# A change to a kernel

A Trainium2 kernel in Tile. Each change is traced through the code before it is run; then its result is given, and at the end why.

## The inputs

From the reference program:

~~~python
D_MODEL = 1024
BATCH = 1
SEQ = 1024
DEPTH = 1
CHUNK = 64
EPS = 1e-6
N_MOD = 6
D_HGRN = 512
D_S5 = 256
D_LRU = 256
D_MIX = D_HGRN + D_S5 + D_LRU
HGRN_HEADS = 4
HGRN_DK = D_HGRN // HGRN_HEADS
S5_GROUP = 16
S5_GROUPS = D_S5 // S5_GROUP
S5_STATE = 64
S5_DT_MIN = 0.001
S5_DT_MAX = 0.1
LRU_BLOCKS = 4
LRU_BLOCK = D_LRU // LRU_BLOCKS
CONV_W = 4
LRU_C = 8.0
PEER_HEADS = 8
N_KEYS = 128
N_EXPERTS = N_KEYS * N_KEYS
PEER_DQ = 256
PEER_TOPK = 16
PEER_BLOCK = 128
IN_COLS = 4 * D_HGRN + D_S5 + 2 * D_LRU
IN_SPLITS = (D_HGRN, 2 * D_HGRN, 3 * D_HGRN, 4 * D_HGRN, 4 * D_HGRN + D_S5, 4 * D_HGRN + D_S5 + D_LRU)
kernel_name = 'hybrid_hgrn2_s5_rglru_peer_adaln'
~~~

The reference program's inputs, by name, type and shape:

~~~text
x: float32 [1, 1024, 1024]
c: float32 [1, 1024]
w_mod: float32 [1, 1024, 6144]
b_mod: float32 [1, 6144]
g_mix: float32 [1, 1024]
w_in: float32 [1, 1024, 2816]
hgrn_lb_logits: float32 [1, 512]
s5_a_re: float32 [1, 16, 64]
s5_a_im: float32 [1, 16, 64]
s5_b_re: float32 [1, 16, 64, 16]
s5_b_im: float32 [1, 16, 64, 16]
s5_c_re: float32 [1, 16, 16, 64]
s5_c_im: float32 [1, 16, 16, 64]
s5_log_dt: float32 [1, 16]
s5_d: float32 [1, 256]
s5_w_glu: float32 [1, 256, 256]
s5_b_glu: float32 [1, 256]
lru_conv_w: float32 [1, 4, 256]
lru_conv_b: float32 [1, 256]
lru_w_a: float32 [1, 4, 64, 64]
lru_b_a: float32 [1, 256]
lru_w_x: float32 [1, 4, 64, 64]
lru_b_x: float32 [1, 256]
lru_lambda: float32 [1, 256]
g_branch: float32 [1, 1024]
w_out: float32 [1, 1024, 1024]
g_ffn: float32 [1, 1024]
peer_w_q: float32 [1, 1024, 2048]
peer_sub_keys: float32 [1, 2, 128, 128]
peer_u: float32 [1, 16384, 1024]
peer_v: float32 [1, 16384, 1024]
g_final: float32 [1024]
~~~

## The kernel

This version passes the check below. Parts that the changes do not touch are left out, as marked.

~~~python
from contextlib import ExitStack
from itertools import chain
import math
import concourse.bass as bass
import concourse.tile as tile
from concourse import mybir
from concourse._compat import with_exitstack
from concourse.masks import make_identity
F32 = mybir.dt.float32
I32 = mybir.dt.int32
U32 = mybir.dt.uint32
U8 = mybir.dt.uint8
F32R = mybir.dt.float32r
AF = mybir.ActivationFunctionType
OP = mybir.AluOpType
AX = mybir.AxisListType
SEQ = 1024
DM = 1024
KT = DM // 128
EPS = 1e-6
BLOCKS = [1, 1, 2, 2, 2]
NTILE = SEQ // 128
DSET = [2, 3, 4, 5]
ND = len(DSET) * 128
TBM = 256
GT = 16
GA = 8
AGB = 3
SB = 4
OB = 6
GK = 2
PS = 3
PH = 1
SG = 4
WB = 6
NQ = 4
UB = 3
UHB = 4
UB = 3
RB = 5
EB = 3
V_DVE = [4, 5, 0, 0, 0, 0, 8, 8]
PLAN = [("F", 0), ("P", 0, None), ("F", 1), ("F", 2), ("F", 3), ("F", 4), ("P", 1, 0), ("P", None, 1), ("D",),
        ("P", 6, None), ("P", 7, 6), ("P", None, 7), ("E",)]
NH = 4
HP = 8
TOPK = 16
NS = HP * TOPK
NK = 128
CANDS = [(a, TOPK // (a + 1)) for a in range(TOPK)]
NCAND = sum(n for _, n in CANDS)
NEG = -3.0e38
COL_Q, COL_F, COL_I, COL_G, COL_U, COL_X, COL_Z = 0, 512, 1024, 1536, 2048, 2304, 2560
VECS = [("c", 8), ("b_mod", 48), ("g_mix", 8), ("g_branch", 8), ("g_ffn", 8), ("hgrn_lb_logits", 4),
# ... lines 55 to 57 left out
def trunk(ctx, tc, x, c, w_mod, b_mod, g_mix, w_in, hgrn_lb_logits, s5_a_re, s5_a_im, s5_b_re, s5_b_im,
# ... lines 59 to 62 left out
    V, S, G, P_, D = nc.vector, nc.scalar, nc.gpsimd, nc.tensor, nc.sync
# ... lines 64 to 69 left out
    keep = ctx.enter_context(tc.tile_pool(name="keep", bufs=1))
    pk_ = ctx.enter_context(tc.tile_pool(name="pk", bufs=2))
    rp = ctx.enter_context(tc.tile_pool(name="rp", bufs=RB))
    rctx, fctx = ExitStack(), ExitStack()
    rows_ = [rp]
    sm = rctx.enter_context(tc.tile_pool(name="sm", bufs=2))
    ps = fctx.enter_context(tc.tile_pool(name="ps", bufs=PS, space=bass.MemoryType.PSUM))
    pg_ = fctx.enter_context(tc.tile_pool(name="pg", bufs=GK, space=bass.MemoryType.PSUM))
    ph = fctx.enter_context(tc.tile_pool(name="ph", bufs=PH, space=bass.MemoryType.PSUM))
    pa = fctx.enter_context(tc.tile_pool(name="pa", bufs=1, space=bass.MemoryType.PSUM))
    const = fctx.enter_context(tc.tile_pool(name="const", bufs=1))
    wp = fctx.enter_context(tc.tile_pool(name="wp", bufs=3))
    hp_ = fctx.enter_context(tc.tile_pool(name="hp", bufs=2))
    pp = fctx.enter_context(tc.tile_pool(name="pp", bufs=1))
    t2 = fctx.enter_context(tc.tile_pool(name="t2", bufs=2))
    gp = fctx.enter_context(tc.tile_pool(name="gp", bufs=1))
    sfp = fctx.enter_context(tc.tile_pool(name="sf", bufs=2))
    def bank():
        return ps.tile([128, 512], F32, name="bank")
    def T4():
        return t2.tile([128, 1024], F32, name="s5", bufs=SB)
    def T2():
        return t2.tile([128, 512], F32, name="t2")
    def TS():
        return T4()[:, 0:512]
    def tile_n(pool, name, shape, n, **kw):
        return pool.tile([128] + shape[:-1] + [TBM], F32, name=name, **kw)[(slice(None),) * len(shape) + (slice(0, n),)]
    def mm(o, l, r, st, sp):
        P_.matmul(o, l, r, start=st, stop=sp)
    ident = keep.tile([128, 128], F32, name="ident")
    make_identity(nc, ident)
    ones = const.tile([128, 128], F32, name="ones")
    V.memset(ones, 1.0)
    epsc = keep.tile([128, 1], F32, name="epsc")
    V.memset(epsc, EPS)
    iof = keep.tile([128, 128], F32, name="iof")
    G.iota(iof, [[1, 128]], base=0, channel_multiplier=0, allow_small_or_imprecise_dtypes=True)
    rows = TS()[:, 0:128]
    V.memset(rows, 0.0)
    col = {}
    r0 = 0
    for nm, n in VECS:
# ... lines 112 to 114 left out
        elif nm in ("s5_a_re", "s5_a_im"):
            ap = ap[0].rearrange("(k two) s -> k (two s)", two=2)
        else:
            ap = ap.rearrange("o (k p) -> (o k) p", p=128)
        S.dma_start(out=rows[r0:r0 + n], in_=ap)
        col[nm] = r0
        r0 += n
    cols = const.tile([128, 128], F32, name="cols")
    b0 = bank()
    P_.transpose(b0[:, 0:128], rows, ident)
    V.tensor_copy(cols, b0[:, 0:128])
    def cv(nm, i=0, n=None):
        a = col[nm] + i
        return cols[:, a:a + (1 if n is None else n)]
    cond = const.tile([128, KT], F32, name="cond")
    S.activation(cond, cv("c", 0, 8), AF.Silu)
    mod = const.tile([128, 48], F32, name="mod")
    def load_w(w, c0):
        t = wp.tile([128, KT, 128], F32, name="w")
        D.dma_start(out=t, in_=w[:, c0:c0 + 128].rearrange("(k p) n -> p k n", p=128))
        return t
    def load_w2(w, k0, c0):
        t = wp.tile([128, 2, 512], F32, name="w")
        D.dma_start(out=t, in_=w[k0 * 128:(k0 + 2) * 128, c0:c0 + 512].rearrange("(k p) n -> p k n", p=128))
        return t
    def mod_rows(a):
        pm = bank()
        for k0 in range(0, KT, 2):
            w = load_w2(w_mod, k0, a * 128)
            for k in range(2):
                mm(pm, cond[:, k0 + k:k0 + k + 1].to_broadcast([128, 128]), w[:, k], k0 + k == 0, k0 + k == KT - 1)
        return pm
    def mod_cols(a):
        pm = mod_rows(a)
        for i in range(4):
            jk = TS()[:, 0:128]
            V.scalar_tensor_tensor(jk, pm[:, i * 128:i * 128 + 128], 1.0, ident, op0=OP.mult, op1=OP.mult,
                                   accum_out=mod[:, a + i:a + i + 1])
        V.tensor_tensor(mod[:, a:a + 4], mod[:, a:a + 4], cv("b_mod", a, 4), OP.add)
    for a in (0, 4, 8, 12):
        mod_cols(a)
    gmod = const.tile([128, KT], F32, name="gmod")
    V.scalar_tensor_tensor(gmod, mod[:, 8:16], 1.0, cv("g_mix", 0, 8), op0=OP.add, op1=OP.mult)
    def load_x(t):
        xt = T4()
        D.dma_start(out=xt, in_=x[t * 128:(t + 1) * 128])
        return xt
    def rstd_rows(ss, n, p=""):
        sm_ = pk_ if p else sfp
        r = sm_.tile([128, 1], F32, name=p + "rs")
        S.activation(r, ss, AF.Sqrt, bias=epsc, scale=1.0 / n)
        r2 = sm_.tile([128, 1], F32, name=p + "rs2")
        V.reciprocal(r2, r)
        return r2
    def rstd_newton(ss, n):
        nw = pk_.tile([128, 3], F32, name="nw")
        a, y, t = [nw[:, i:i + 1] for i in range(3)]
        V.tensor_scalar(a, ss, 1.0 / n, EPS, op0=OP.mult, op1=OP.add)
        V.tensor_single_scalar(t.bitcast(I32), a.bitcast(I32), 1, OP.arith_shift_right)
        V.tensor_scalar(y.bitcast(I32), t.bitcast(I32), -1.0, float(0x5F3759DF), op0=OP.mult, op1=OP.add)
        for _ in range(4):
            V.scalar_tensor_tensor(t, y, a, y, op0=OP.mult, op1=OP.mult)
            V.tensor_scalar(t, t, -0.5, 1.5, op0=OP.mult, op1=OP.add)
            V.tensor_tensor(y, y, t, OP.mult)
        return y
    def sumsq(xt, scr, p=""):
        ss = (pk_ if p else sfp).tile([128, 1], F32, name=p + "ss")
        S.activation(scr, xt, AF.Square, accum_out=ss)
        return ss
    it_ = TS()[:, 0:128].bitcast(I32)
    G.iota(it_, [[1, 128]], base=0, channel_multiplier=0)
    is_ = TS()[:, 0:128].bitcast(I32)
    G.iota(is_, [[0, 128]], base=0, channel_multiplier=1)
# ... lines 188 to 194 left out
    V.scalar_tensor_tensor(xm, xf, 1.0, sf, op0=OP.add, op1=OP.mult)
    masks = const.tile([128, 8, 128], U8, name="masks")
# ... lines 197 to 202 left out
    lbt = const.tile([128, 4, 4], F32, name="lbt")
# ... lines 204 to 208 left out
    lb = const.tile([128, 4], F32, name="lb")
    V.tensor_tensor(lb, lbt[:, 3], lbt[:, 3], OP.subtract)
    lb1 = const.tile([128, 4], F32, name="lb1")
    V.tensor_scalar(lb1, lb, -1.0, 1.0, op0=OP.mult, op1=OP.add)
    bd = const.tile([128, 4, 128], F32, name="bd")
# ... lines 214 to 218 left out
    sp = const.tile([128, 8, 2], F32, name="sp")
# ... lines 220 to 233 left out
    spp = const.tile([128, 2], F32, name="spp")
    spn = const.tile([128, 2], F32, name="spn")
    V.tensor_scalar(spp, sp[:, 7], 8.0, None, op0=OP.mult)
    V.tensor_scalar(spn, sp[:, 7], -8.0, None, op0=OP.mult)
    CW = [6.28125, 0.0019350051879882812, 3.0199159819567e-07]
    MAGIC = 12582912.0
    PI = 3.1415925
    def reduce_angle(a, n, tmp):
        V.tensor_scalar(tmp, a, 1.0 / (2.0 * math.pi), MAGIC, op0=OP.mult, op1=OP.add)
        V.tensor_scalar(tmp, tmp, MAGIC, None, op0=OP.subtract)
        for k in CW:
            V.scalar_tensor_tensor(a, tmp, -k, a, op0=OP.mult, op1=OP.add)
        V.tensor_scalar(a, a, PI, -PI, op0=OP.min, op1=OP.max)
    halfpi = const.tile([128, 1], F32, name="halfpi")
    V.memset(halfpi, math.pi / 2)
    def sincos(s_out, c_out, a, tmp):
        S.activation(s_out, a, AF.Sin)
        S.activation(tmp, a, AF.Abs)
        S.activation(c_out, tmp, AF.Sin, bias=halfpi, scale=-1.0)
    ld = const.tile([8, 2], F32, name="ld")
    S.dma_start(out=ld, in_=s5_log_dt.rearrange("o (k two) -> (o k) two", two=2))
# ... lines 255 to 258 left out
    z5 = const.tile([128, 16, 8], F32, name="z5")
# ... lines 260 to 274 left out
    V.tensor_scalar(nr, abr, 1.0, None, op0=OP.subtract)
# ... lines 276 to 286 left out
        S.dma_start(out=t, in_=a[0].rearrange("(k two) s c -> (two s) k c", two=2))
    bT = const.tile([128, 2, 8, 128], F32, name="bT")
# ... lines 289 to 307 left out
    cT = const.tile([128, 3, 2, 128], F32, name="cT")
# ... lines 309 to 320 left out
    dec = const.tile([128, 8, 128], F32, name="dec")
# ... lines 322 to 324 left out
    G.iota(tau, [[1, 128]], base=1, channel_multiplier=0, allow_small_or_imprecise_dtypes=True)
    rotc = const.tile([128, 8, 128], F32, name="rotc")
    rots = const.tile([128, 8, 128], F32, name="rots")
    for half in range(2):
# ... lines 329 to 335 left out
    wglu = const.tile([128, 2, 256], F32, name="wglu")
    S.dma_start(out=wglu, in_=s5_w_glu[0].rearrange("(k p) n -> p k n", p=128))
    skT = const.tile([128, 2, 128], F32, name="skT")
    sk = TS()[:, 0:256].rearrange("p (a d) -> p a d", a=2)
    S.dma_start(out=sk, in_=peer_sub_keys[0].rearrange("a k d -> k a d"))
# ... lines 341 to 344 left out
    io50 = sm.tile([128, NCAND], F32, name="io50")
    G.iota(io50, [[1, NCAND]], base=0, channel_multiplier=0, allow_small_or_imprecise_dtypes=True)
    state = const.tile([128, NH, 128], F32, name="state")
    V.memset(state, 0.0)
    s5s = const.tile([128, 2, 8], F32, name="s5s")
    V.memset(s5s, 0.0)
    xc_tail = const.tile([128, 2, 3], F32, name="xc_tail")
    V.memset(xc_tail, 0.0)
    lru_h = const.tile([128, 2], F32, name="lru_h")
    V.memset(lru_h, 0.0)
    bcast = {}
    x1d = tc.dram_tile([SEQ, DM], F32, name="x1d")
    h2r = tc.dram_tile([SEQ, DM], F32, name="h2r")
    h2d = tc.dram_tile([128, KT, ND], F32, name="h2d")
    gd = tc.dram_tile([ND // GT, 128, NK, GT], F32, name="gd")
    gff = const.tile([128, KT], F32, name="gff")
    def bc_row(nm, a):
        t = (keep if nm == "gt2" else const).tile([128, DM], F32, name=nm)
        for half in range(2):
            hs = slice(half * 512, half * 512 + 512)
            c0 = a * 128 + half * 512
            br = T2()
            D.dma_start(out=br, in_=b_mod[:, c0:c0 + 512].to_broadcast([128, 512]))
            V.tensor_tensor(t[:, hs], mod_rows(a + 4 * half), br, OP.add)
        bcast[nm] = t
    def late_mod():
        bc_row("gt1", 16)
        for a in (24, 28, 32, 36):
            mod_cols(a)
        V.scalar_tensor_tensor(gff, mod[:, 32:40], 1.0, cv("g_ffn", 0, 8), op0=OP.add, op1=OP.mult)
    def branch_norm(y, ks, n):
        TB = y[0].shape[-1]
        sq = [None] * len(ks)
        pb = bank()
        for i, k in enumerate(ks):
            s_ = TS()[:, 0:TB]
            S.activation(s_, y[k], AF.Square)
            mm(pb[:, 0:TB], ones, s_, i == 0, i == len(ks) - 1)
        r = TS()[:, 0:TB]
        S.activation(r, pb[:, 0:TB], AF.Sqrt, bias=epsc, scale=1.0 / n)
        V.reciprocal(r, r)
        for k in ks:
            V.scalar_tensor_tensor(y[k], y[k], cv("g_branch", k), r, op0=OP.mult, op1=OP.mult)
    def norm_T(xt, hT, j, sc_, sh_):
        xn = T4()
        r = rstd_rows(sumsq(xt, xn), DM)
        S.activation(xn, xt, AF.Copy, scale=r)
        for half in range(2):
            bk = bank()
            for k in range(4):
                kk = 4 * half + k
                P_.transpose(bk[:, k * 128:k * 128 + 128], xn[:, kk * 128:kk * 128 + 128], ident)
            for k in range(4):
                kk = 4 * half + k
                S.activation(hT[:, kk, j * 128:j * 128 + 128], bk[:, k * 128:k * 128 + 128], AF.Identity,
                             bias=sh_[:, kk:kk + 1], scale=sc_[:, kk:kk + 1])
    def front(t0, NT):
        TB = 128 * NT
        hT = tile_n(hp_, "hT", [KT, TB], TB)
        for j in range(NT):
            norm_T(load_x(t0 + j), hT, j, gmod, mod[:, 0:8])
        def proj(c0):
            w = load_w(w_in, c0)
            bk = bank()
            for k in range(KT):
                mm(bk[:, 0:TB], w[:, k], hT[:, k], k == 0, k == KT - 1)
            return bk[:, 0:TB]
        f = tile_n(pp, "f", [NH, TB], TB)
        q = tile_n(pp, "q", [NH, TB], TB)
        kk_ = tile_n(pp, "kk_", [NH, TB], TB)
        v = pp.tile([128, TBM // 128, 512], F32, name="v")
        u = tile_n(pp, "u", [2, TB], TB)
        xc = pp.tile([128, 2, TBM + 3], F32, name="xc")[:, :, 0:TB + 3]
# ... lines 418 to 420 left out
        for h in range(NH):
            S.activation(f[:, h], f[:, h], AF.Identity, bias=lb[:, h:h + 1], scale=lb1[:, h:h + 1])
        S.activation(kk_, f, AF.Identity, bias=ones[:, 0:1], scale=-1.0)
        for h in range(NH):
            S.activation(q[:, h], proj(COL_Q + 128 * h), AF.Silu)
        vb = [bank() for _ in range(NT)]
        for k0 in range(0, KT, 2):
            w = load_w2(w_in, k0, COL_I)
            for j in range(NT):
                for k in range(2):
                    mm(vb[j], hT[:, k0 + k, j * 128:j * 128 + 128], w[:, k], k0 + k == 0, k0 + k == KT - 1)
        for j in range(NT):
            S.copy(v[:, j], vb[j])
        V.tensor_copy(xc[:, :, 0:3], xc_tail)
# ... lines 435 to 441 left out
        E_ = G if t0 > 0 else V
        def s5_parts():
            ys = tile_n(t2, "ys", [2, TB], TB, bufs=1)
            for cc in range(NT):
                cs_ = slice(cc * 128, cc * 128 + 128)
                for qg in range(2):
                    yield
                    kq = slice(4 * qg, 4 * qg + 4)
                    w = T4().rearrange("p (r k t) -> p r k t", r=2, k=4)
                    x_ = T4().rearrange("p (r k t) -> p r k t", r=2, k=4)
                    pb = [bank().rearrange("p (k t) -> p k t", k=4) for _ in range(2)]
                    for j in range(4):
                        for ri in range(2):
                            mm(pb[ri][:, j], bT[:, ri, 4 * qg + j], u[:, qg, cs_], True, True)
                    rc = rotc[:, kq].unsqueeze(1).to_broadcast([128, 2, 4, 128])
                    rs = rots[:, kq].unsqueeze(1).to_broadcast([128, 2, 4, 128])
# ... lines 458 to 479 left out
                    V.scalar_tensor_tensor(ys[:, qg, cs_], u[:, qg, cs_], cv("s5_d", qg), py[:, 0:128],
                                           op0=OP.mult, op1=OP.add)
            yield
            S.activation(ys, ys, AF.Gelu_apprx_tanh)
            for qo in range(2):
                pg = bank()
                for qi in range(2):
                    mm(pg[:, 0:TB], wglu[:, qi, qo * 128:qo * 128 + 128], ys[:, qi], qi == 0, qi == 1)
                S.activation(u[:, qo], pg[:, 0:TB], AF.Sigmoid, bias=cv("s5_b_glu", qo))
            V.tensor_tensor(u, u, ys, OP.mult)
        def lru_parts():
# ... lines 491 to 494 left out
            for i in range(2):
                V.tensor_scalar(xv[:, i], xc[:, i, 0:TB], cv("lru_conv_w", i), cv("lru_conv_b", i),
                                op0=OP.mult, op1=OP.add)
                for w in range(1, 4):
                    V.scalar_tensor_tensor(xv[:, i], xc[:, i, w:w + TB], cv("lru_conv_w", 2 * w + i), xv[:, i],
                                           op0=OP.mult, op1=OP.add)
            yield
            for i in range(2):
                pg = bank()
                mm(pg[:, 0:TB], bd[:, i], xv[:, i], True, True)
                mm(pg[:, TB:2 * TB], bd[:, 2 + i], xv[:, i], True, True)
                S.activation(ga[:, i], pg[:, 0:TB], AF.Sigmoid, bias=cv("lru_b_a", i))
                S.activation(gi[:, i], pg[:, TB:2 * TB], AF.Sigmoid, bias=cv("lru_b_x", i))
            for i in range(2):
                S.activation(aw[:, i], ga[:, i], AF.Tanh, scale=spp[:, i:i + 1])
                S.activation(ga[:, i], ga[:, i], AF.Exp, scale=spn[:, i:i + 1])
            yield
            V.tensor_tensor(gi, gi, xv, OP.mult)
            S.activation(xv, ga, AF.Square)
# ... lines 514 to 519 left out
            V.tensor_tensor(zg, xv, zg, OP.mult)
            yield
        yh = f
        cks = [slice(cc * 128, cc * 128 + 128) for cc in range(NT)]
        scT = []
        for cc in range(NT):
            sc_ = t2.tile([128, NH, 128], F32, name="scT", bufs=2)
            G.memset(sc_, 0.0)
            scT.append(sc_)
        def level(m):
            for cc in range(NT):
                pk = ph.tile([128, NH, 128], F32, name="pk")
                for h in range(NH):
                    mm(pk[:, h], kk_[:, h, cks[cc]], q[:, h, cks[cc]], True, True)
                V.copy_predicated(scT[cc], masks[:, m].unsqueeze(1).to_broadcast([128, NH, 128]), pk)
        parts = chain(lru_parts(), s5_parts())
        level(0)
        next(parts, None)
        V.tensor_tensor(q, q, f, OP.mult)
        pr = f
        for m in range(7):
            level(m + 1)
            next(parts, None)
            bs = 1 << m
            n = TB // (2 * bs)
            qv = q.rearrange("p h (n e b) -> p h n e b", e=2, b=bs)[:, :, :, 1]
            kv = kk_.rearrange("p h (n e b) -> p h n e b", e=2, b=bs)[:, :, :, 0]
            prv = pr.rearrange("p h (n e) -> p h n e", e=2)
            prn = sfp.tile([128, NH, TBM // (2 * bs)], F32, name=f"pr{m}", bufs=1)[:, :, 0:n]
            if bs == 1:
                qv, kv = qv[:, :, :, 0], kv[:, :, :, 0]
                V.tensor_tensor(qv, qv, prv[:, :, :, 0], OP.mult)
                V.tensor_tensor(kv, kv, prv[:, :, :, 1], OP.mult)
            else:
                V.tensor_tensor(qv, qv, prv[:, :, :, 0].unsqueeze(3).to_broadcast([128, NH, n, bs]), OP.mult)
                V.tensor_tensor(kv, kv, prv[:, :, :, 1].unsqueeze(3).to_broadcast([128, NH, n, bs]), OP.mult)
            V.tensor_tensor(prn, prv[:, :, :, 0], prv[:, :, :, 1], OP.mult)
            pr = prn
        for cc in range(NT):
            cs_ = cks[cc]
            po = bank()
            for h in range(NH):
                hs = slice(h * 128, h * 128 + 128)
                mm(po[:, hs], v[:, cc, hs], scT[cc][:, h], True, False)
                mm(po[:, hs], state[:, h], q[:, h, cs_], False, True)
            pt = bank()
            for h in range(NH):
                P_.transpose(pt[:, h * 128:h * 128 + 128], kk_[:, h, cs_], ident)
            kt = T2()
            S.copy(kt, pt)
            pst = bank()
            for h in range(NH):
                hs = slice(h * 128, h * 128 + 128)
                mm(pst[:, hs], kt[:, hs], v[:, cc, hs], True, True)
            for h in range(NH):
                V.scalar_tensor_tensor(state[:, h], state[:, h], pr[:, h, cc:cc + 1], pst[:, h * 128:h * 128 + 128],
# ... lines 576 to 579 left out
            S.copy(o_, po)
            pn = bank()
            mm(pn, ones, sq, True, True)
            rn = T2()
            S.activation(rn, pn, AF.Sqrt, bias=epsc, scale=1.0 / 128)
            V.reciprocal(rn, rn)
            V.tensor_tensor(yh[:, :, cs_], o_.rearrange("p (h t) -> p h t", h=NH),
                            rn.rearrange("p (h t) -> p h t", h=NH), OP.mult)
        for _ in parts:
            pass
        g = tile_n(pp, "q", [NH, TB], TB)
        for h in range(NH):
            S.activation(g[:, h], proj(COL_G + 128 * h), AF.Silu)
        V.tensor_tensor(yh, yh, g, OP.mult)
        y = [yh[:, h] for h in range(NH)] + [u[:, i] for i in range(2)] + [zg[:, i] for i in range(2)]
        if t0 == 0:
            late_mod()
        branch_norm(y, [0, 1, 2, 3], 512)
        branch_norm(y, [4, 5], 256)
        branch_norm(y, [6, 7], 256)
        xts = [load_x(t0 + j) for j in range(NT)]
        for half in range(2):
            po = [bank() for _ in range(NT)]
            for k0 in range(0, KT, 2):
                w = load_w2(w_out, k0, half * 512)
                for j in range(NT):
                    for k in range(2):
                        mm(po[j], y[k0 + k][:, j * 128:j * 128 + 128], w[:, k], k0 + k == 0, k0 + k == KT - 1)
            hs = slice(half * 512, half * 512 + 512)
            for j in range(NT):
                t = T2()
                V.tensor_tensor(t, po[j], bcast["gt1"][:, hs], OP.mult)
                V.tensor_tensor(xts[j][:, hs], xts[j][:, hs], t, OP.add)
        h2s = []
        h2T = tile_n(hp_, "hT", [KT, TB], TB)
        for j in range(NT):
            D.dma_start(out=x1d[(t0 + j) * 128:(t0 + j + 1) * 128], in_=xts[j])
            norm_T(xts[j], h2T, j, gff, mod[:, 24:32])
            if t0 + j in DSET:
                tk = DSET.index(t0 + j) * 128
                D.dma_start(out=h2d[:, :, tk:tk + 128], in_=h2T[:, :, j * 128:j * 128 + 128])
                h2s.append(None)
                continue
            h2 = T4()
            for half in range(2):
                bk = bank()
                for k in range(4):
                    kk = 4 * half + k
                    P_.transpose(bk[:, k * 128:k * 128 + 128], h2T[:, kk, j * 128:j * 128 + 128], ident)
                S.copy(h2[:, half * 512:half * 512 + 512], bk)
            D.dma_start(out=h2r[(t0 + j) * 128:(t0 + j + 1) * 128], in_=h2)
            h2s.append(None)
        vals = [sm.tile([128, 16, TOPK], F32, name="vals", bufs=2) for _ in range(NT)]
        inds = [sm.tile([128, 16, TOPK], U32, name="inds", bufs=2) for _ in range(NT)]
        for hpi in range(2 * HP):
            w = load_w(w_q, hpi * 128)
            bk = bank()
            for k in range(KT):
                mm(bk[:, 0:TB], w[:, k], h2T[:, k], k == 0, k == KT - 1)
            qT = t2.tile([128, TBM], F32, name="qT", bufs=2)[:, 0:TB]
            S.copy(qT, bk[:, 0:TB])
            bs = bank()
            for j in range(NT):
                mm(bs[:, j * 128:j * 128 + 128], qT[:, j * 128:j * 128 + 128], skT[:, hpi % 2], True, True)
            sc = t2.tile([128, TBM], F32, name="sc", bufs=2)[:, 0:TB]
            S.copy(sc, bs[:, 0:TB])
            for j in range(NT):
                sj = sc[:, j * 128:j * 128 + 128]
                top16(vals[j][:, hpi], inds[j][:, hpi], sj, 128)
        res = []
        for j in range(NT):
            res.append(route(vals[j], inds[j], E_, t0 + j in DSET))
            if t0 + j in DSET:
                gates(DSET.index(t0 + j), res[-1][0])
        return h2s, res
    def top16(vo, io, s_, n):
        rest = sm.tile([128, n], F32, name=f"rest{n}")
        V.max(vo[:, 0:8], s_)
        V.max_index(io[:, 0:8], vo[:, 0:8], s_)
        V.match_replace(rest, vo[:, 0:8], s_, NEG)
        V.max(vo[:, 8:16], rest)
        V.max_index(io[:, 8:16], vo[:, 8:16], rest)
    def route(vals, inds, E_, dense):
        vv = vals.rearrange("p (h e) k -> p h e k", e=2)
        fi = sm.tile([128, 16, TOPK], F32, name="fi", bufs=1)
        V.tensor_copy(fi, inds)
        fv = fi.rearrange("p (h e) k -> p h e k", e=2)
        V.tensor_scalar(fv[:, :, 0], fv[:, :, 0], float(NK), None, op0=OP.mult)
        cand = sm.tile([128, HP, NCAND], F32, name="cand", bufs=1)
        cidx = sm.tile([128, HP, NCAND], F32, name="cidx", bufs=1)
        o = 0
        for a, n in CANDS:
            if n > 1:
                for dst, s_ in ((cand, vv), (cidx, fv)):
                    V.tensor_tensor(dst[:, :, o:o + n], s_[:, :, 1, 0:n],
                                    s_[:, :, 0, a:a + 1].to_broadcast([128, HP, n]), OP.add)
                o += n
        m = NCAND - o
        for dst, s_ in ((cand, vv), (cidx, fv)):
            V.tensor_tensor(dst[:, :, o:], s_[:, :, 0, TOPK - m:], s_[:, :, 1, 0:1].to_broadcast([128, HP, m]), OP.add)
        best = sm.tile([128, HP, TOPK], F32, name="best", bufs=1)
        pos = sm.tile([128, HP, TOPK], U32, name="pos", bufs=1)
        for h in range(HP):
            top16(best[:, h], pos[:, h], cand[:, h], NCAND)
        pf = sm.tile([128, HP, TOPK], F32, name="pf", bufs=1)
        V.tensor_copy(pf, pos)
        ef = sm.tile([128, HP, TOPK], F32, name="ef", bufs=1)
        for h in range(HP):
            oh = sm.tile([128, TOPK, NCAND], F32, name="oh", bufs=1)
            V.tensor_tensor(oh, io50.unsqueeze(1).to_broadcast([128, TOPK, NCAND]),
                            pf[:, h].unsqueeze(2).to_broadcast([128, TOPK, NCAND]), OP.is_equal)
            E_.tensor_tensor(oh, oh, cidx[:, h].unsqueeze(1).to_broadcast([128, TOPK, NCAND]), OP.mult)
            V.tensor_reduce(ef[:, h], oh, AX.X, OP.add)
        eid = (sm if dense else pk_).tile([128, HP * TOPK], I32, name="pos" if dense else "eid", bufs=1 if dense else EB)
        V.tensor_copy(eid, ef.rearrange("p h k -> p (h k)"))
        gate = (sm if dense else pk_).tile([128, HP, TOPK], F32, name="pf" if dense else "gate", bufs=1 if dense else EB)
        V.tensor_tensor(gate, best, best[:, :, 0:1].to_broadcast([128, HP, TOPK]), OP.subtract)
        S.activation(gate, gate, AF.Exp)
        if dense:
            ti = sm.tile([128, 2, NS], I32, name="fi", bufs=1)
        gs = sm.tile([128, HP], F32, name="gs")
        V.tensor_reduce(gs, gate, AX.X, OP.add)
        V.reciprocal(gs, gs)
        V.tensor_tensor(gate, gate, gs.unsqueeze(2).to_broadcast([128, HP, TOPK]), OP.mult)
        if not dense:
            return eid, gate
        V.tensor_single_scalar(ti[:, 0], eid, 7, OP.arith_shift_right)
        V.tensor_single_scalar(ti[:, 1], eid, 127, OP.bitwise_and)
        tf = sm.tile([128, HP, NCAND], F32, name="cand", bufs=1).rearrange("p h n -> p (h n)")[:, 0:2 * NS]
        tf = tf.rearrange("p (a s) -> p a s", a=2)
        V.tensor_copy(tf, ti)
        bk = pg_.tile([128, 4, 128], F32, name="gk")
        P_.transpose(bk[:, 0], tf[:, 0], ident)
        P_.transpose(bk[:, 1], tf[:, 1], ident)
        P_.transpose(bk[:, 2], gate.rearrange("p h k -> p (h k)"), ident)
        tT = gp.tile([128, 3, NS], F32, name="tT", bufs=len(DSET))
        S.copy(tT, bk[:, 0:3])
        S.activation(tT[:, 1], bk[:, 1], AF.Copy, scale=-1.0)
        return tT, None
    class Tok:
        pass
    def u_start(t, h2, eid, gate):
        o = Tok()
        o.t, o.h2, o.eid, o.gate = t, h2, eid, gate
        o.act = pk_.tile([128, NS], F32, name="act", bufs=3)
        if t not in DSET:
            o.h2 = pk_.tile([128, DM], F32, name="h2", bufs=1)
            S.dma_start(out=o.h2, in_=h2r[t * 128:(t + 1) * 128])
        return o
    def gates(j, tT):
        for c in range(128 // GT):
            stg = gp.tile([128, NK, GT], F32, name="stg", bufs=1)
            for q in range(GT // 4):
                pg = pg_.tile([128, 4, 128], F32, name="gk")
                for i in range(4):
                    t = c * GT + q * 4 + i
                    ts = slice(t, t + 1)
                    o2 = gp.tile([128, 128], F32, name="o2", bufs=OB)
                    S.activation(o2, iof, AF.Abs, bias=tT[:, 1, ts])
                    S.activation(o2, o2, AF.Relu, bias=ones[:, 0:1], scale=-1.0)
                    o1 = gp.tile([128, 128], F32, name="o1", bufs=OB)
                    V.tensor_scalar(o1, iof, tT[:, 0, ts], tT[:, 2, ts], op0=OP.is_equal, op1=OP.mult)
                    mm(pg[:, i], o2, o1, True, True)
                S.copy(stg[:, :, q * 4:q * 4 + 4].rearrange("p a t -> p t a"), pg)
            D.dma_start(out=gd[j * (128 // GT) + c], in_=stg)
    def dense():
        fctx.close()
        rctx.close()
        dv = ctx.enter_context(tc.tile_pool(name="dv", bufs=2))
        nt = len(DSET)
        dk = ctx.enter_context(tc.tile_pool(name="dk", bufs=1))
        dp = ctx.enter_context(tc.tile_pool(name="dp", bufs=2))
        dps = ctx.enter_context(tc.tile_pool(name="dps", bufs=2, space=bass.MemoryType.PSUM))
        acc = dk.tile([128, nt, DM], F32, name="acc")
        QW = DM // NQ
        hh = dk.tile([128, KT, ND], F32R, name="hh")
        hl = dk.tile([128, KT, ND], F32R, name="hl")
        for k in range(KT):
            hr = dp.tile([128, ND], F32, name="ag", bufs=AGB)
# ... lines 759 to 762 left out
        for g in range(NK):
            rs_ = slice(g * 128, g * 128 + 128)
            un = dp.tile([128, DM], F32, name="un", bufs=UB)
            D.dma_start(out=un, in_=u_tab[rs_])
            if g % GA == 0:
                gt = dp.tile([128, ND // GT, GA, GT], F32, name="gt")
                D.dma_start(out=gt, in_=gd[:, :, g:g + GA].rearrange("c p a t -> p c a t"))
            us = []
            for half in range(2):
                uh = dp.tile([128, 4, 128], F32R, name="uh", bufs=UHB)
                ul = dp.tile([128, 4, 128], F32R, name="ul", bufs=UHB)
                us.append((uh, ul))
                bk = dps.tile([128, 4, 128], F32, name="T")
                for k in range(4):
                    kk = 4 * half + k
                    P_.transpose(bk[:, k], un[:, kk * 128:kk * 128 + 128], ident)
                S.copy(uh, bk)
                V.tensor_tensor(ul, bk, uh.bitcast(F32), OP.subtract)
            pA = dps.tile([128, 512], F32, name="A")[:, 0:ND]
            for k in range(KT):
                uh, ul = us[k // 4]
                mm(pA, uh[:, k % 4], hh[:, k], k == 0, False)
                mm(pA, ul[:, k % 4], hh[:, k], False, False)
                mm(pA, uh[:, k % 4], hl[:, k], False, k == KT - 1)
            ag = dp.tile([128, ND], F32, name="ag", bufs=AGB)
            S.activation(ag, pA, AF.Gelu_apprx_tanh)
            agv = ag.rearrange("p (c t) -> p c t", t=GT)
            V.tensor_tensor(agv, agv, gt[:, :, g % GA], OP.mult)
            w = dp.tile([128, 2, ND], F32R, name="w", bufs=WB)
            S.copy(w[:, 0], ag)
            V.tensor_tensor(w[:, 1], ag, w[:, 0].bitcast(F32), OP.subtract)
            ws.append(w)
            if len(ws) < SG:
                continue
            g0 = g + 1 - SG
            for qd in range(NQ):
                qs = slice(qd * QW, qd * QW + QW)
                vn = dv.tile([128, SG, QW], F32, name="vn", bufs=UB)
                D.dma_start(out=vn, in_=v_tab[g0 * 128:(g + 1) * 128, qs].rearrange("(e p) d -> p e d", p=128))
                vh = dv.tile([128, SG, QW], F32R, name="vh")
                S.copy(vh, vn)
                vl = dv.tile([128, SG, QW], F32R, name="vl")
                G.tensor_tensor(vl, vn, vh.bitcast(F32), OP.subtract)
                for j0 in range(0, nt, 2):
                    pv = dps.tile([128, 2, QW], F32, name="V", bufs=4)
                    for j in range(2):
                        js = slice((j0 + j) * 128, (j0 + j) * 128 + 128)
                        for e in range(SG):
                            mm(pv[:, j], ws[e][:, 0, js], vh[:, e], e == 0, False)
                            mm(pv[:, j], ws[e][:, 0, js], vl[:, e], False, False)
                            mm(pv[:, j], ws[e][:, 1, js], vh[:, e], False, e == SG - 1)
                    a = acc[:, j0:j0 + 2, qs]
                    if g0 == 0:
                        V.tensor_copy(a, pv)
                    else:
                        V.tensor_tensor(a, a, pv, OP.add)
            ws = []
        dense.end = acc, dp, dv
    def dense_end():
        acc, dp, dv = dense.end
        QW = DM // NQ
        for j in range(len(DSET)):
            tmp = dp.tile([128, DM], F32, name="un", bufs=UB)
            V.tensor_tensor(tmp, acc[:, j], bcast["gt2"], OP.mult)
            finish(DSET[j], tmp, lambda: dv.tile([128, DM], F32, name="vn", bufs=UB))
    def u_slot(o, k):
        ur = rows_[0].tile([128, DM], F32, name="row")
        G.indirect_dma_start(out=ur, out_offset=None, in_=u_tab,
                             in_offset=bass.IndirectOffsetOnAxis(ap=o.eid[:, k:k + 1], axis=0))
        V.scalar_tensor_tensor(ur, ur, 1.0, o.h2, op0=OP.mult, op1=OP.mult, accum_out=o.act[:, k:k + 1])
    def v_start(o):
        o.wgt = pk_.tile([128, NS], F32, name="wgt")
        S.activation(o.wgt, o.act, AF.Gelu_apprx_tanh)
        V.tensor_tensor(o.wgt, o.wgt, o.gate.rearrange("p h k -> p (h k)"), OP.mult)
        o.acc = pa.tile([128, DM], F32, name="acc") if V_DVE[o.t] < 8 else None
        o.fin = pk_.tile([128, DM], F32, name="fin", bufs=1)
        on_dve = lambda k: k % 8 < V_DVE[o.t]
        o.dv = on_dve
        o.on_pe = [k for k in range(NS) if not on_dve(k)]
        o.on_dve = [k for k in range(NS) if on_dve(k)]
    def v_slot(o, k):
        vr = rows_[0].tile([128, DM], F32, name="row")
        G.indirect_dma_start(out=vr, out_offset=None, in_=v_tab,
                             in_offset=bass.IndirectOffsetOnAxis(ap=o.eid[:, k:k + 1], axis=0))
        if o.dv(k):
            if k == o.on_dve[0]:
                V.tensor_scalar(o.fin, vr, o.wgt[:, k:k + 1], None, op0=OP.mult)
            else:
                V.scalar_tensor_tensor(o.fin, vr, o.wgt[:, k:k + 1], o.fin, op0=OP.mult, op1=OP.add)
            return
        dg = pk_.tile([128, 128], F32, name="dg", bufs=2)
        S.activation(dg, ident, AF.Copy, scale=o.wgt[:, k:k + 1])
        for half in range(2):
            hs = slice(half * 512, half * 512 + 512)
            mm(o.acc[:, hs], dg, vr[:, hs], k == o.on_pe[0], k == o.on_pe[-1])
    def v_end(o):
        t, tmp = o.t, o.fin
        if o.acc is not None:
            V.tensor_tensor(tmp, tmp, o.acc, OP.add)
        V.tensor_tensor(tmp, tmp, bcast["gt2"], OP.mult)
        finish(t, tmp, lambda: rows_[0].tile([128, DM], F32, name="row"))
    def finish(t, tmp, row):
        xt, gfin = row(), row()
        S.dma_start(out=gfin, in_=g_final.rearrange("(o d) -> o d", o=1).to_broadcast([128, DM]))
        S.dma_start(out=xt, in_=x1d[t * 128:(t + 1) * 128])
        V.tensor_tensor(tmp, tmp, xt, OP.add)
        r = rstd_newton(sumsq(tmp, xt, "f"), DM)
        V.scalar_tensor_tensor(tmp, tmp, r, gfin, op0=OP.mult, op1=OP.mult)
        S.dma_start(out=out[t * 128:(t + 1) * 128], in_=tmp)
    blocks, t0 = [], 0
    for n in BLOCKS:
        blocks.append((t0, n))
        t0 += n
    toks = {}
    def run_front(b):
        t0, n = blocks[b]
        h2s, res = front(t0, n)
        for j in range(n):
            toks[t0 + j] = (t0 + j, h2s[j], *res[j])
        if b == 0:
            bc_row("gt2", 40)
    def phase(tu, tv):
        o = v = None
        if tu is not None:
            o = toks[tu] = u_start(*toks[tu])
        if tv is not None:
            v = toks[tv]
            v_start(v)
        for k in range(NS):
            if o is not None:
                u_slot(o, k)
            if v is not None:
                v_slot(v, k)
        if v is not None:
            v_end(v)
    for step in PLAN:
        if step[0] == "F":
            run_front(step[1])
        elif step[0] == "D":
            dense()
        elif step[0] == "E":
            dense_end()
        else:
            phase(step[1], step[2])
_INS = ['x', 'c', 'w_mod', 'b_mod', 'g_mix', 'w_in', 'hgrn_lb_logits', 's5_a_re', 's5_a_im', 's5_b_re', 's5_b_im',
# ... lines 908 to 910 left out
_OUTS = [((1, 1024, 1024), 'float32')]
def kernel(**inputs):
# ... lines 913 to 919 left out
    for name in _INS:
        a = _np.ascontiguousarray(inputs[name])
        arrays[f"in_{name}_dram"] = a
        args.append(nc.dram_tensor(f"in_{name}_dram", a.shape, _mybir.dt.from_np(a.dtype), kind="ExternalInput").ap())
    for i, (shape, dtype) in enumerate(_OUTS):
        dt = _mybir.dt.from_np(_np.dtype(dtype))
        args.append(nc.dram_tensor(f"out_{i}_dram", shape, dt, kind="ExternalOutput").ap())
    with _tile.TileContext(nc, schedule_with_timeline_sim=True) as tc:
        trunk(tc, *args)
    r = _run(nc, [arrays], core_ids=[0])
# ... lines 930 to 932 left out
~~~

## The check

Each version is built for the chip and then run in the instruction-level simulator with its race detector on. The run must end, and the outputs must be finite and agree with the reference within bounds. A version can fail by a data race, a semaphore race, a deadlock, NaN or inf, wrong values, a read of memory that it has not written, or a refusal by the build. The simulator fills memory that was never written with NaN and refuses most reads of bytes that still belong to an earlier tile. Tile gives a tile its slot at its first write; tiles of one tag take their slots in the order in which the code first writes them, while other ready work may be reordered; a deadlock over slots is found when the kernel is built. The race detector takes semaphore waits and drains, with what follows from them, as order. Queue order serves between TensorE's matmuls and transposes, except in the row-tile case below; on another engine it does not order a compute instruction's write after an earlier compute instruction's read, whatever the distance. It also counts as data races, when nothing orders them, two engines on one PSUM bank and 32-partition quadrant, reads included; two matmuls from different row tiles of one tiling mode into one bank and quadrant; and two Pool instructions in which different Q7 cores both read or both write the same 16 partitions, the cores being counted from each operand's start partition. A wait on an engine's compute instruction covers its earlier compute instructions. Most reads of SBUF or PSUM bytes last written under another tensor's name are refused, padding included.

## Change 1, to the kernel above

~~~diff
--- before.py
+++ after.py
@@ -31,7 +31,10 @@
 GK = 2
 PS = 3
 PH = 1
+PW = 2
+DEFER = (1, 2)
 SG = 4
+O2_DVE = (2, 3)
 WB = 6
 NQ = 4
 UB = 3
@@ -39,9 +42,7 @@
 UB = 3
 RB = 5
 EB = 3
-V_DVE = [4, 5, 0, 0, 0, 0, 8, 8]
-PLAN = [("F", 0), ("P", 0, None), ("F", 1), ("F", 2), ("F", 3), ("F", 4), ("P", 1, 0), ("P", None, 1), ("D",),
-        ("P", 6, None), ("P", 7, 6), ("P", None, 7), ("E",)]
+PLAN = [("F", 0), ("P", 0, None), ("F", 1), ("F", 2), ("F", 3), ("F", 4), ("P", 1, 0), ("D",), ("P", 6, None), ("P", 7, 6), ("P", None, 7), ("E",)]
 NH = 4
 HP = 8
 TOPK = 16
@@ -76,7 +77,7 @@
     ps = fctx.enter_context(tc.tile_pool(name="ps", bufs=PS, space=bass.MemoryType.PSUM))
     pg_ = fctx.enter_context(tc.tile_pool(name="pg", bufs=GK, space=bass.MemoryType.PSUM))
     ph = fctx.enter_context(tc.tile_pool(name="ph", bufs=PH, space=bass.MemoryType.PSUM))
-    pa = fctx.enter_context(tc.tile_pool(name="pa", bufs=1, space=bass.MemoryType.PSUM))
+    pw = fctx.enter_context(tc.tile_pool(name="pw", bufs=PW, space=bass.MemoryType.PSUM))
     const = fctx.enter_context(tc.tile_pool(name="const", bufs=1))
     wp = fctx.enter_context(tc.tile_pool(name="wp", bufs=3))
     hp_ = fctx.enter_context(tc.tile_pool(name="hp", bufs=2))
@@ -398,11 +399,13 @@
                 kk = 4 * half + k
                 S.activation(hT[:, kk, j * 128:j * 128 + 128], bk[:, k * 128:k * 128 + 128], AF.Identity,
                              bias=sh_[:, kk:kk + 1], scale=sc_[:, kk:kk + 1])
+    later, side = [], []
     def front(t0, NT):
         TB = 128 * NT
         hT = tile_n(hp_, "hT", [KT, TB], TB)
         for j in range(NT):
             norm_T(load_x(t0 + j), hT, j, gmod, mod[:, 0:8])
+        steps = [0]
         def proj(c0):
             w = load_w(w_in, c0)
             bk = bank()
@@ -527,6 +530,10 @@
             G.memset(sc_, 0.0)
             scT.append(sc_)
         def level(m):
+            for _ in range(2):
+                if side and side[0].gi_frame is not None and steps[0] < 16:
+                    next(side[0])
+                    steps[0] += 1
             for cc in range(NT):
                 pk = ph.tile([128, NH, 128], F32, name="pk")
                 for h in range(NH):
@@ -610,7 +617,6 @@
                 t = T2()
                 V.tensor_tensor(t, po[j], bcast["gt1"][:, hs], OP.mult)
                 V.tensor_tensor(xts[j][:, hs], xts[j][:, hs], t, OP.add)
-        h2s = []
         h2T = tile_n(hp_, "hT", [KT, TB], TB)
         for j in range(NT):
             D.dma_start(out=x1d[(t0 + j) * 128:(t0 + j + 1) * 128], in_=xts[j])
@@ -618,7 +624,6 @@
             if t0 + j in DSET:
                 tk = DSET.index(t0 + j) * 128
                 D.dma_start(out=h2d[:, :, tk:tk + 128], in_=h2T[:, :, j * 128:j * 128 + 128])
-                h2s.append(None)
                 continue
             h2 = T4()
             for half in range(2):
@@ -628,17 +633,19 @@
                     P_.transpose(bk[:, k * 128:k * 128 + 128], h2T[:, kk, j * 128:j * 128 + 128], ident)
                 S.copy(h2[:, half * 512:half * 512 + 512], bk)
             D.dma_start(out=h2r[(t0 + j) * 128:(t0 + j + 1) * 128], in_=h2)
-            h2s.append(None)
+        return h2T
+    def product_keys(t0, NT, h2T):
+        TB = 128 * NT
         vals = [sm.tile([128, 16, TOPK], F32, name="vals", bufs=2) for _ in range(NT)]
         inds = [sm.tile([128, 16, TOPK], U32, name="inds", bufs=2) for _ in range(NT)]
         for hpi in range(2 * HP):
             w = load_w(w_q, hpi * 128)
-            bk = bank()
+            bk = pw.tile([128, 512], F32, name="wq")
+            bs = bk[:, 256:512]
             for k in range(KT):
                 mm(bk[:, 0:TB], w[:, k], h2T[:, k], k == 0, k == KT - 1)
             qT = t2.tile([128, TBM], F32, name="qT", bufs=2)[:, 0:TB]
             S.copy(qT, bk[:, 0:TB])
-            bs = bank()
             for j in range(NT):
                 mm(bs[:, j * 128:j * 128 + 128], qT[:, j * 128:j * 128 + 128], skT[:, hpi % 2], True, True)
             sc = t2.tile([128, TBM], F32, name="sc", bufs=2)[:, 0:TB]
@@ -646,12 +653,17 @@
             for j in range(NT):
                 sj = sc[:, j * 128:j * 128 + 128]
                 top16(vals[j][:, hpi], inds[j][:, hpi], sj, 128)
+            yield
+        E_ = G if t0 > 0 else V
         res = []
+        while later:
+            gates(*later.pop(0))
         for j in range(NT):
-            res.append(route(vals[j], inds[j], E_, t0 + j in DSET))
+            res.append(route(vals[j], inds[j], E_, DSET.index(t0 + j) if t0 + j in DSET else None))
             if t0 + j in DSET:
-                gates(DSET.index(t0 + j), res[-1][0])
-        return h2s, res
+                later.append((DSET.index(t0 + j), res[-1][0]))
+        for j in range(NT):
+            toks[t0 + j] = (t0 + j, None, *res[j])
     def top16(vo, io, s_, n):
         rest = sm.tile([128, n], F32, name=f"rest{n}")
         V.max(vo[:, 0:8], s_)
@@ -659,7 +671,8 @@
         V.match_replace(rest, vo[:, 0:8], s_, NEG)
         V.max(vo[:, 8:16], rest)
         V.max_index(io[:, 8:16], vo[:, 8:16], rest)
-    def route(vals, inds, E_, dense):
+    def route(vals, inds, E_, j):
+        dense = j is not None
         vv = vals.rearrange("p (h e) k -> p h e k", e=2)
         fi = sm.tile([128, 16, TOPK], F32, name="fi", bufs=1)
         V.tensor_copy(fi, inds)
@@ -714,7 +727,8 @@
         P_.transpose(bk[:, 2], gate.rearrange("p h k -> p (h k)"), ident)
         tT = gp.tile([128, 3, NS], F32, name="tT", bufs=len(DSET))
         S.copy(tT, bk[:, 0:3])
-        S.activation(tT[:, 1], bk[:, 1], AF.Copy, scale=-1.0)
+        if j not in O2_DVE:
+            S.activation(tT[:, 1], bk[:, 1], AF.Copy, scale=-1.0)
         return tT, None
     class Tok:
         pass
@@ -735,8 +749,11 @@
                     t = c * GT + q * 4 + i
                     ts = slice(t, t + 1)
                     o2 = gp.tile([128, 128], F32, name="o2", bufs=OB)
-                    S.activation(o2, iof, AF.Abs, bias=tT[:, 1, ts])
-                    S.activation(o2, o2, AF.Relu, bias=ones[:, 0:1], scale=-1.0)
+                    if j in O2_DVE:
+                        V.tensor_scalar(o2, iof, tT[:, 1, ts], None, op0=OP.is_equal)
+                    else:
+                        S.activation(o2, iof, AF.Abs, bias=tT[:, 1, ts])
+                        S.activation(o2, o2, AF.Relu, bias=ones[:, 0:1], scale=-1.0)
                     o1 = gp.tile([128, 128], F32, name="o1", bufs=OB)
                     V.tensor_scalar(o1, iof, tT[:, 0, ts], tT[:, 2, ts], op0=OP.is_equal, op1=OP.mult)
                     mm(pg[:, i], o2, o1, True, True)
@@ -834,31 +851,17 @@
         o.wgt = pk_.tile([128, NS], F32, name="wgt")
         S.activation(o.wgt, o.act, AF.Gelu_apprx_tanh)
         V.tensor_tensor(o.wgt, o.wgt, o.gate.rearrange("p h k -> p (h k)"), OP.mult)
-        o.acc = pa.tile([128, DM], F32, name="acc") if V_DVE[o.t] < 8 else None
         o.fin = pk_.tile([128, DM], F32, name="fin", bufs=1)
-        on_dve = lambda k: k % 8 < V_DVE[o.t]
-        o.dv = on_dve
-        o.on_pe = [k for k in range(NS) if not on_dve(k)]
-        o.on_dve = [k for k in range(NS) if on_dve(k)]
     def v_slot(o, k):
         vr = rows_[0].tile([128, DM], F32, name="row")
         G.indirect_dma_start(out=vr, out_offset=None, in_=v_tab,
                              in_offset=bass.IndirectOffsetOnAxis(ap=o.eid[:, k:k + 1], axis=0))
-        if o.dv(k):
-            if k == o.on_dve[0]:
-                V.tensor_scalar(o.fin, vr, o.wgt[:, k:k + 1], None, op0=OP.mult)
-            else:
-                V.scalar_tensor_tensor(o.fin, vr, o.wgt[:, k:k + 1], o.fin, op0=OP.mult, op1=OP.add)
-            return
-        dg = pk_.tile([128, 128], F32, name="dg", bufs=2)
-        S.activation(dg, ident, AF.Copy, scale=o.wgt[:, k:k + 1])
-        for half in range(2):
-            hs = slice(half * 512, half * 512 + 512)
-            mm(o.acc[:, hs], dg, vr[:, hs], k == o.on_pe[0], k == o.on_pe[-1])
+        if k == 0:
+            V.tensor_scalar(o.fin, vr, o.wgt[:, k:k + 1], None, op0=OP.mult)
+        else:
+            V.scalar_tensor_tensor(o.fin, vr, o.wgt[:, k:k + 1], o.fin, op0=OP.mult, op1=OP.add)
     def v_end(o):
         t, tmp = o.t, o.fin
-        if o.acc is not None:
-            V.tensor_tensor(tmp, tmp, o.acc, OP.add)
         V.tensor_tensor(tmp, tmp, bcast["gt2"], OP.mult)
         finish(t, tmp, lambda: rows_[0].tile([128, DM], F32, name="row"))
     def finish(t, tmp, row):
@@ -874,11 +877,18 @@
         blocks.append((t0, n))
         t0 += n
     toks = {}
+    def drain(side):
+        for g in side:
+            for _ in g:
+                pass
+        side.clear()
     def run_front(b):
         t0, n = blocks[b]
-        h2s, res = front(t0, n)
-        for j in range(n):
-            toks[t0 + j] = (t0 + j, h2s[j], *res[j])
+        h2T = front(t0, n)
+        drain(side)
+        side[:] = [product_keys(t0, n, h2T)]
+        if b not in DEFER:
+            drain(side)
         if b == 0:
             bc_row("gt2", 40)
     def phase(tu, tv):
~~~

### Trace

1. Hunks in diff order.
 - Constants: `PW = 2`, `DEFER = (1, 2)` and `O2_DVE = (2, 3)` added; `V_DVE` removed; `PLAN` rewritten on one line.
 - PSUM pools: `pa` (`acc`, 4 KiB per partition) replaced by `pw` (tag `wq`, two slots).
 - `later, side` lists and a `steps` counter added; `level` now advances a generator.
 - `front` returns `h2T`; the rest becomes the generator `product_keys`, with both matmul groups in one `wq` bank.
 - `gates` is called later through `later`; `route` takes an index `j`.
 - `tT[:, 1]` stays positive for j in (2, 3), and `o2` is then made by VectorE.
 - `v_start`, `v_slot` and `v_end` lose the PE path (`acc`, tag `dg`); everything accumulates in `fin`.
 - `drain` added; `run_front` rewritten.

2. `PLAN`. `BLOCKS = [1, 1, 2, 2, 2]` gives tiles 0; 1; 2,3; 4,5; 6,7. The old list had `("P", 1, 0), ("P", None, 1), ("D",)`. The new list has `("P", 1, 0), ("D",)`. Is tile 1's second half moved elsewhere? The v arguments in the new list are None, 0, None, 6, 7. Tile 1 never appears as `tv`. `phase` calls `v_start`, `v_slot` and `v_end` only `if tv is not None`, so `v_end` never runs for tile 1.

3. Who else could write `out[128:256]`? The printed writer is `S.dma_start(out=out[t * 128:(t + 1) * 128], in_=tmp)` in `finish`. It is called from `v_end` (t = 0, 6, 7) and from `dense_end` (t in `DSET` = 2, 3, 4, 5). That is seven tiles out of eight. Part of `dense` is left out, but the lines omitted there lie in the loop that loads `hh` and `hl`, and `DSET` does not contain 1. Rows 128 to 255 of the output therefore keep their initial contents. By the check's statement, memory never written holds NaN. This is followed to a failure at the output comparison, provided the build and the run get that far.

4. PSUM space. Before: `ps` 3, `pg` 2, `ph` 1, and `pa` one tile of 1024 fp32 = 2 banks, in all 8. After: 3 + 2 + 1 + `pw` 2 × 1 = 8. The Trainium skill's PSUM page gives 8 banks of 2 KiB per partition. It fits exactly. SBUF loses `dg` and gains no tag.

5. The generator count. `level` is called for m = 0 and then 1 to 7, eight calls with at most two steps each, so 16. `product_keys` yields once for each of `range(2 * HP)` = 16. Does the sixteenth `next` raise StopIteration? It stops at the sixteenth yield, so the frame still exists; the tail runs in `drain(side)` after `front` returns. In `front` of block 2, `side` holds block 1's generator; in block 3, block 2's; in block 4 it is empty, because block 3 is not in `DEFER`. Closed by `steps[0] < 16`.

6. Can the deferral deadlock on `hT` (two slots)? Block 1 writes `hT` in slot 0 and `h2T` in slot 1. Block 2's `hT` takes slot 0, whose last reader is `proj(COL_G ...)` of block 1. Block 2's `h2T` then needs a free slot; slot 1 is free once block 1's 16 projections have read it. All 16 are issued during the eight `level` calls, before `h2T = tile_n(hp_, "hT", ...)` is written. Block 3 repeats the pattern with block 2's `h2T`. No cycle.

7. Other tags under interleaving. The generator body takes `w`, `wq`, `qT`, `sc`, `rest128`, `vals` and `inds`, and no `bank()` slot, so a front section holding several banks does not wait on it. `vals` and `inds` have two slots: block 1 uses one, and block 2's pair is first written in block 3's levels, after `route` of block 1 was drained. `eid` and `gate` have `EB = 3` slots for tiles 0, 1, 6, 7. The fourth waits for the last read of an earlier tile, in `("P", 1, 0)` at the latest; that phase needs toks 0 and 1, both earlier, and nothing of tile 7, so ready work can release the slot.

8. The shared bank: `bs = bk[:, 256:512]`. Projection writes columns 0 to TB ≤ 256, accumulated over k = 0..7. ScalarE copies it to `qT`. The score matmuls read `qT`, so they start after that copy. Their start flag clears the bank's bits, but per the PSUM page of the Trainium skill it clears bits, not data, and the first group is already finished and evacuated. ScalarE then copies `bs` into `sc` after the matmuls. With NT = 2 the score columns are 256 to 383 and 384 to 511, each a single-matmul group. No access by PE and ScalarE overlaps in the bank, because of the `qT` and `bs` dependencies.

9. The gates. Block 2's drain appends j = 0, 1 to `later`; block 3 runs `gates` for those and appends 2, 3; block 4 runs `gates` for 2, 3 before its own `route`. All of `gd` is written before `dense`. `tT` has four slots, one per dense tile, so the delayed reads keep their data.

10. The `O2_DVE` branch. For j = 2, 3, `S.copy(tT, bk[:, 0:3])` leaves row 1 as the positive index, and `V.tensor_scalar(o2, iof, tT[:, 1, ts], None, op0=OP.is_equal)` compares it with `iof`, values 0 to 127. The old form gave relu(1 − |iof − idx|), the same one-hot for integers. The operand is a [128, 1] fp32 pointer scalar in SBUF, legal for VectorE; `o1` already compares row 0 so.

11. The v path. At k = 0 `fin` is set by `V.tensor_scalar`, and k = 1 to 127 accumulate on it. `v_end` reads `fin` only. No use of `o.acc`, `o.dv` or `V_DVE` is left in the printed lines. `toks` is filled in `product_keys` before `P 0` (block 0 is not deferred) and before `("P", 1, 0)`. Tile 1's `act` is written and never read, which harms no slot: `act` has three.

12. Omitted lines of `kernel`, `s5_parts` and `lru_parts` do not change which tiles `PLAN` finishes. Ranking: steps 4 to 11 found no build refusal, race or cycle. The missing `("P", None, 1)` is certain on every schedule. The forecast is that the run ends with output rows 128 to 255 unwritten, thus NaN; finite wrong values would follow only if the output buffer began as zeros.

Verdict before the run: it produces NaN or inf (chance of passing: 3 in 100).

### Result

The version produced NaN or inf.

~~~text
output 0 (1, 1024, 1024): relative error nan (under 2e-2 is asked for); farthest at (0, 128, 0): nan for -0.054148703813552856; 131072 of 1048576 elements are not finite
~~~

## Trying a fix

Steps 2 and 3 found this: the new PLAN names no phase with tv = 1, so v_end and finish never run for tile 1. The message's 131072 elements are 128 rows of 1024, and its place (0, 128, 0) is the first element of tile 1.

~~~diff
--- before.py
+++ after.py
@@ -43,5 +43,5 @@
 RB = 5
 EB = 3
-PLAN = [("F", 0), ("P", 0, None), ("F", 1), ("F", 2), ("F", 3), ("F", 4), ("P", 1, 0), ("D",), ("P", 6, None), ("P", 7, 6), ("P", None, 7), ("E",)]
+PLAN = [("F", 0), ("P", 0, None), ("F", 1), ("F", 2), ("F", 3), ("F", 4), ("P", 1, 0), ("D",), ("P", 6, 1), ("P", 7, 6), ("P", None, 7), ("E",)]
 NH = 4
 HP = 8
~~~

The phase ("P", 6, 1) finishes tile 1, so all eight tiles reach finish. Its eid, gate, act, wgt and fin lie in pk_, and its rows in rp, both open after dense closes fctx and rctx. Tile 7 reuses the slots of tile 0 in act, eid and gate, so no new cycle arises, and ("P", 7, 6) already has this pattern. A wrong value that the NaN hid remains the main risk, a small one. Chance of passing: 93 in 100.

The patched version passed the check.

The run confirms that the patched `PLAN` gives finite output within bounds; the patched version was not run on a chip. The patch cures the fault, since `("P", 6, 1)` makes `finish` store tile 1. It gives up only tile 6's phase without a second half beside it. The entries now cover all eight tiles. The deferral and the `O2_DVE` branch passed with it, but no run tested either alone.

## Why change 1 failed

The deciding rule is the check's: memory never written holds NaN, and the outputs must be finite. The code supplies the rest, since `phase` reaches `v_end` only `if v is not None`. Before the change, `("P", None, 1)` gave tile 1 that call.

A chip would be harmed too (not run): no printed instruction there stores tile 1's output, so those rows would keep whatever the buffer held, finite or not.

The trace in hindsight. The forecast was right, by the real cause. Step 2 decided it by finding that tile 1 never appears as `tv`, and step 3 by counting the stored tiles; both findings hold. The NaN settles step 12's reservation about a buffer of zeros, which was too narrow: any finite contents, not zeros alone, would have left those rows finite and wrong. Step 3's remark that the omitted lines of `dense` "lie in the loop that loads `hh` and `hl`" was a guess: `ws` is used in the loop over `g` with no printed initialisation before it, so some may lie outside the loop that loads `hh` and `hl`. The result bears out that none of them stores tile 1. The failing run reached the output comparison, so no earlier refusal or deadlock stopped it, and the pass of the patched version shows no second fault behind the NaN.

To carry over. When a change rewrites a schedule list such as `PLAN`, list for every tile which entries finish it (here `P`, or `D` and `E`) and confirm that every output row range has a store.
